# A change to a kernel

A Trainium2 kernel in raw Bass. Each change is traced through the code before it is run; then its result is given, and at the end why.

## The inputs

From the reference program:

~~~python
D_MODEL = 1024
BATCH = 1
SEQ = 512
DEPTH = 1
D_MIX = D_MODEL
HEAD_DIM = 64
RWKV_WIDTH = D_MIX // 2
SB_WIDTH = D_MIX - RWKV_WIDTH
RWKV_HEADS = RWKV_WIDTH // HEAD_DIM
SB_HEADS = SB_WIDTH // HEAD_DIM
DECAY_LORA = 64
ICLR_LORA = 64
SHIFT_COLS = 3 * RWKV_WIDTH + DECAY_LORA + ICLR_LORA
RWKV_COLS = SHIFT_COLS + RWKV_WIDTH
SB_COLS = 4 * SB_WIDTH
IN_COLS = RWKV_COLS + SB_COLS
Q_BLOCK = 128
NORM_EPS = 1e-6
GN_EPS = 64e-5
N_MIXERS = 4
CHUNK = 64
CONV_K = 5
PLE_DIM = 256
GDN_QK_HEADS = 8
GDN_V_HEADS = 16
GDN_HEAD_DIM = 128
GDN_KEY_WIDTH = GDN_QK_HEADS * GDN_HEAD_DIM
GDN_VAL_WIDTH = GDN_V_HEADS * GDN_HEAD_DIM
GDN_CONV_CH = 2 * GDN_KEY_WIDTH + GDN_VAL_WIDTH
GDN_IN = GDN_CONV_CH + GDN_VAL_WIDTH + 4 * GDN_V_HEADS
M2_D_INNER = 2 * D_MODEL
M2_HEAD_DIM = 64
M2_HEADS = M2_D_INNER // M2_HEAD_DIM
M2_GROUPS = 4
M2_HEADS_PER_GROUP = M2_HEADS // M2_GROUPS
M2_STATE = 128
M2_CONV_CH = M2_D_INNER + 2 * M2_GROUPS * M2_STATE
HG_EXPAND = 128
GLA_HEADS = 4
def setup_inputs(seed=0):
    out = dict(first_inputs(seed))
    for name, value in second_inputs(seed + 1).items():
        if name != "x":
            out[name + "_2"] = value
    return out
def setup_inputs(seed=0):
    import zlib
    import numpy as np
    out = dict(_drawn_inputs(seed))
    spreads = {}
    factors = {'decay_w2': 3.48,
     'k_k': 6.434,
     'k_a': 4.229,
     'rwkv_ln_w': 4.797,
     'rwkv_ln_b': 7.968,
     'sb_norm_g': 4.571,
     'gdn_norm_w_2': 5.218,
     'moe_b_group_2': 140.477,
     'moe_b_router_2': 18.805}
    for name, (base, spread) in spreads.items():
        noise = np.random.default_rng([zlib.crc32(name.encode()), seed]).standard_normal(out[name].shape)
        drawn = base * np.exp(spread * noise) if base else spread * noise
        out[name] = jnp.asarray(drawn.astype(out[name].dtype))
    for name, factor in factors.items():
        out[name] = (out[name] * factor).astype(out[name].dtype)
    return out
~~~

## The kernel

This version passes the check below. Parts that the changes do not touch are left out, as marked.

~~~python
from contextlib import ExitStack
import math
import numpy as np
import concourse.bass as bass
from concourse import mybir
F32 = mybir.dt.float32
BF16 = mybir.dt.bfloat16
U8 = mybir.dt.uint8
U32 = mybir.dt.uint32
I32 = mybir.dt.int32
ALU = mybir.AluOpType
ACT = mybir.ActivationFunctionType
X_AXIS = mybir.AxisListType.X
P = 128
SEQ, D = 512, 1024
NT = SEQ // P
ND = D // P
HD = 64
QB = 32
# ... lines 20 to 31 left out
LEVELS = 7
# ... lines 33 to 40 left out
    def step(self, name=None):
        self.k += 1
        if name is not None:
            self.names[name] = self.k
        n, self.owed = 1 + self.owed, 0
        return self.sem, self.unit * n
# ... lines 47 to 57 left out
    def at(self, name, i=None):
        if "steps" in self.names or "per iteration" in self.names:
            return self.sem, self.value(self.names[name], i)
        return self.sem, self.value(self.names.get(name, 1), i)
# ... lines 62 to 77 left out
def repeat(ap, n):
    return ap.unsqueeze(1).to_broadcast([ap.shape[0], n, ap.shape[1]])
def build(nc, a, out, book):
    ctx = ExitStack()
    def sb(name, shape, dt=F32):
# ... lines 83 to 91 left out
    ident = sb("ident", [P, P])
# ... lines 93 to 98 left out
    quad = sb("quad", [P, LEVELS - 1, 4, HD], U8)
# ... lines 100 to 108 left out
    ps = ctx.enter_context(nc.psum_tensor("ps", [P, 8, 512], F32))
    FIXED, FSLOTS = 4, P // 2
# ... lines 111 to 183 left out
        for name, at, n in PARAMS:
# ... lines 185 to 211 left out
    def _(pool):
# ... lines 213 to 215 left out
        def keep(out_, in_, pattern, op, base, mult):
            link(pool.affine_select(out=out_, in_=in_, pattern=pattern, compare_op=op, fill=0.0, base=base,
                                    channel_multiplier=mult))
# ... lines 219 to 221 left out
        pool.nop().then_inc(*su_pool.step("ident"))
# ... lines 223 to 236 left out
        for lv in range(LEVELS - 1):
# ... lines 238 to 259 left out
    def _(pe):
        pe.wait_ge(*su_pool.at("ident"))
        pe.wait_ge(c_in, 16)
        pe.transpose(ps[:, 1, 0:ND], crow[0:ND, :], ident[0:ND, 0:ND]).then_inc(*su_pe.step("c column"))
# ... lines 264 to 351 left out
    tok = take(NT, 3, P)
# ... lines 353 to 358 left out
    U = take(P)
    bonus = take(SEQ)
    maskQ = take(4, P)
    N_ = take(2, NT, P)
    TT_ = take(2, NT, P)
    Tc = take(2, NT, HD)
    TTc = take(2, NT, HD)
    Vc = take(2, NT, HD)
    HALF = (slice(0, HD), slice(HD, P))
    QUARTER = [slice(r * QB, r * QB + QB) for r in range(4)]
    WID = [SEQ - j * P for j in range(NT)]
    OFF = (0, 512, 1024, 896)
# ... lines 371 to 388 left out
    Q = yT[:, ND:2 * ND, :].rearrange("p k n -> p (k n)").rearrange("p (h c j t) -> p h c j t", h=2, c=NT, j=4)
    lo_pe, lo_dve, lo_act, lo_pool = steps("lora_products"), steps("lora_vector"), steps("lora_scalar"), steps("lora_pool")
    rw_pe, rw_dve, rw_act, rw_pool = steps("rwkv_products"), steps("rwkv_vector"), steps("rwkv_scalar"), steps("rwkv_pool")
# ... lines 392 to 404 left out
    def mixed_part(pe, bank, lo, hi):
        t, h, mm = bank // 2, bank % 2, None
        for i in range(lo, hi):
            k = MIX[i]
            mm = pe.matmul(ps[:, bank, :], yT[:, k, t * P:(t + 1) * P], wo1(k)[:, 512 * h:512 * h + 512], start=(i == 0), stop=(i == ND - 1))
        return mm
# ... lines 411 to 415 left out
    def _(sp):
# ... lines 417 to 428 left out
        def body(n, last):
# ... lines 430 to 436 left out
            if last:
# ... lines 438 to 442 left out
                sp.wait_ge(*rw_pe.at("sb O", n))
# ... lines 444 to 457 left out
    def _(pe):
# ... lines 459 to 480 left out
        KEPT = ["sb q", "sb k", "raw 0", "raw 1"]
        def next_products(n, lo, hi):
            for s in range(lo, hi):
                i, k = s // ND, s % ND
                w, j, name = NEXT[i]
                if k == 0 and i >= 2:
                    pe.wait_ge(*rw_act.at(KEPT[i - 2], n))
# ... lines 488 to 495 stand in the diff
            pe.wait_ge(*lo_act.end())
            pe.wait_ge(*lo_dve.end())
            pe.wait_ge(*lo_pool.end())
            pe.wait_ge(*rw_act.at("sb k", n - 1))
            for j in range(NT):
                for h in range(2):
                    r = slice(h * HD, h * HD + HD)
# ... lines 503 to 508 left out
            pe.wait_ge(*rw_act.at("raw 3", n - 1))
            pe.wait_ge(*rw2_in.at("in", n))
            for j in range(2):
                r = slice(j * HD, j * HD + HD)
# ... lines 513 to 547 left out
            for c in range(NT):
                cs = slice(c * P, c * P + P)
                if c == 1:
                    pe.wait_ge(*rw_dve.at("bonus", n))
                if c >= 2:
                    pe.wait_ge(*rw_act.at(f"tok {c - 2}", n))
                for j, src in enumerate((BK[:, 0, cs], BK[:, 1, cs], rkv[:, 2, cs])):
                    mm = pe.transpose(ps[:, 7 - c % 2, j * P:(j + 1) * P], src, ident[:])
                mm.then_inc(*rw_pe.step(f"tok {c}"))
            pe.wait_ge(*rw_act.at("sb weights 1", n))
            for c in range(NT):
                cs = slice(c * P, c * P + P)
                if c >= 2:
                    pe.wait_ge(*rw_dve.at(f"Q 1 {c - 2}", n))
                for part in range(2):
                    for h in range(2):
                        r = slice(h * HD, h * HD + HD)
                        ar = AR[r, c, :, :].rearrange("p j t -> p (j t)")
                        mm = pe.matmul(ps[:, 2 * (c % 2) + h, 256 * part:256 * part + 256], BK[r, part, cs], ar, start=True, stop=True)
                        if part:
                            mm.then_inc(*rw_pe.step(f"Q {h} {c}"))
                for h in range(2):
                    r = slice(h * HD, h * HD + HD)
# ... lines 571 to 583 stand in the diff
                    next_products(n, lo, hi)
# ... lines 585 to 592 stand in the diff
                    for h in range(2):
                        r = slice(h * HD, h * HD + HD)
# ... lines 595 to 659 stand in the diff
                    pe.wait_ge(*rw_act.at(f"RU {c - 1}", n))
                for h in range(2):
                    r = slice(h * HD, h * HD + HD)
                    mm = pe.matmul(ps[:, 0, r], Q[:, h, c, 2, :], tok[:, c, 2, r], start=(h == 0), stop=(c == 0 and h == 1), skip_group_check=True)
                if c:
# ... lines 665 to 673 left out
                for h in range(2):
                    r = slice(h * HD, h * HD + HD)
                    mm = pe.matmul(ps[:, 1, r], TT_[:, h, c, :], RU[:, r], start=True, stop=True)
                mm.then_inc(*rw_pe.step(f"U {c}"))
                fill(c, 1)
                if c < NT - 1:
                    pe.matmul(ps[:, 2, 0:P], tok[:, c, 1, :], tok[:, c, 2, :], start=True, stop=False)
                pe.wait_ge(*rw_act.at(f"U {c}", n))
                if c < NT - 1:
                    pe.matmul(ps[:, 2, 0:P], tok[:, c, 0, :], U, start=False, stop=True).then_inc(*rw_pe.step(f"S1 {c}"))
                fill(c, 2)
                for part in range(2):
                    for h in range(2):
                        r = slice(h * HD, h * HD + HD)
                        of = tok[:, c, 2, r] if part else U[:, r]
# ... lines 689 to 710 left out
    def _(act):
# ... lines 712 to 715 left out
        S = lo_act
# ... lines 717 to 723 left out
        for j in range(4):
            act.wait_ge(*lo_pe.at(f"proj {j}"))
            act.activation(mixraw[:, j, 1:SEQ + 1] if j < 3 else gpair, ps[:, FIRST[j], :], ACT.Copy).then_inc(*lo_act.step())
        QSCALE = (HD ** -0.5, 1.0)
        for j in range(2):
            act.wait_ge(*lo_pe.at(f"sb {j}"))
            act.activation(qk[:, j, :], ps[:, 5 + j, :], ACT.Copy, scale=QSCALE[j]).then_inc(*lo_act.step())
        lo_act.close()
        act.wait_ge(*lo_pool.end())
        S = rw_act
        rw_act.credit(act)
        def body(n, last):
# ... lines 736 to 753 left out
            act.activation(graw, ps[:, 7, :], ACT.Copy).then_inc(*rw_act.step("sb g"))
# ... lines 755 to 768 left out
            act.activation(vtok.rearrange("p t c -> p (t c)"), ps[:, 7, :], ACT.Copy).then_inc(*rw_act.step("sb v"))
            weights(1)
            for c in range(NT):
                act.wait_ge(*rw_pe.at(f"tok {c}", n))
                act.activation(tok[:, c, :, :].rearrange("p j t -> p (j t)"), ps[:, 7 - c % 2, 0:3 * P], ACT.Copy)\
                   .then_inc(*rw_act.step(f"tok {c}"))
# ... lines 775 to 778 left out
            for h in range(2):
                act.wait_ge(*rw_pe.at(f"A {h}", n))
                act.activation(N_[:, h, :, :].rearrange("p c t -> p (c t)"), ps[:, 4 + h, :], ACT.Copy)\
                   .then_inc(*rw_act.step(f"N {h}"))
            for lv in range(1, LEVELS):
# ... lines 784 to 794 stand in the diff
                    act.activation(osb, ps[:, 7, :], ACT.Copy).then_inc(*rw_act.step("sb O"))
                    act.activation(osq, ps[:, 7, :], ACT.Square).then_inc(*rw_act.step("sb O^2"))
            act.wait_ge(*rw_dve.at("sb sums eps", n))
            link(act.activation(osq, osq, ACT.Ln))
            act.activation(osq, osq, ACT.Exp, scale=-0.5).then_inc(*rw_act.step("sb rstd"))
            def keep(i, name):
                if last:
                    return rw_act.skip(name)
                act.wait_ge(*rw_pe.at(("sb q", "sb k", "proj 0", "proj 1", "proj 2", "projected")[i], n))
                src = ps[:, 5 + i % 2, :]
                if i < 2:
                    act.activation(qk[:, i, :], src, ACT.Copy, scale=QSCALE[i]).then_inc(*rw_act.step(name))
                elif i < 5:
# ... lines 808 to 813 stand in the diff
                act.activation(RU, ps[:, 0, 0:P], ACT.Copy).then_inc(*rw_act.step(f"RU {c}"))
                act.wait_ge(*rw_pe.at(f"U {c}", n))
# ... lines 816 to 822 stand in the diff
            act.wait_ge(*rw_dve.at("Y dev", n))
            act.activation(ysq, ysb, ACT.Square).then_inc(*rw_act.step("Y dev^2"))
            act.wait_ge(*rw_dve.at("var eps", n))
            link(act.activation(ysq, ysq, ACT.Ln))
            act.activation(ysq, ysq, ACT.Exp, scale=-0.5).then_inc(*rw_act.step("rstd"))
            keep(5, "raw 3")
# ... lines 829 to 834 left out
    def _(pool):
# ... lines 836 to 839 left out
        S = lo_pool
        link(pool.memset(TT_[HALF[1], :, :, HALF[0]], 0.0))
# ... lines 842 to 847 left out
        pool.tensor_copy(mask_by[:], ident[:]).then_inc(*lo_pool.step())
        def identity(S):
            pool.tensor_tensor(TTc.rearrange("p h c t -> p (h c) t"), repeat(identc[:], 2 * NT), repeat(ones[:, 0:HD], 2 * NT), ALU.mult)\
# ... lines 851 to 853 left out
        S = rw_pool
        rw_pool.credit(pool)
        def body(n, last):
# ... lines 857 to 863 left out
            for h in range(2):
                pool.wait_ge(*rw_dve.at(f"T {h} {LEVELS - 2}", n))
# ... lines 866 to 872 left out
    def _(dve):
# ... lines 874 to 879 left out
        S = lo_dve
# ... lines 881 to 895 left out
        S = rw_dve
        rw_dve.credit(dve)
        def body(n, last):
# ... lines 899 to 906 left out
            def softplus(h):
# ... lines 908 to 910 left out
                of = [spl[h][:, OFF[j]:OFF[j] + WID[j]] for j in range(NT)]
                link(dve.tensor_tensor(wt[:, h, 2 * P:3 * P], of[2][:, P:2 * P], of[3], ALU.add))
                dve.tensor_tensor(wt[:, h, 0:P], of[1][:, P:2 * P], of[2][:, 0:P], ALU.add).then_inc(*rw_dve.step())
                dve.tensor_tensor(wt[:, h, P:2 * P], of[1][:, 2 * P:3 * P], wt[:, h, 2 * P:3 * P], ALU.add)\
                   .then_inc(*rw_dve.step(f"sb sums {h}"))
            for j in (1, 0, 2):
                if j == 1:
                    dve.wait_ge(*lo_act.end())
                dve.wait_ge(*rw_act.at(f"raw {j}", n - 1))
# ... lines 920 to 925 left out
            dve.wait_ge(*rw_act.at("raw 3", n - 1))
# ... lines 927 to 955 left out
            for c in range(NT):
                for h in range(2):
                    dve.wait_ge(*rw_pe.at(f"Q {h} {c}", n))
                    dve.tensor_tensor(Q[:, h, c, :, :].rearrange("p j t -> p (j t)"), ps[:, 2 * (c % 2) + h, :],
                                      maskQ.rearrange("p j t -> p (j t)"), ALU.mult).then_inc(*rw_dve.step(f"Q {h} {c}"))
            dve.wait_ge(*rw_pool.at("identity", n - 1))
            dve.wait_ge(*rw_dve.last())
            for h in range(2):
                hold(dve).then_inc(*rw_dve.step())
                for q in HALF:
                    dve.copy_predicated(TTc[q, h, :, :], repeat(quad[q, 0, 0, :], NT), Q[q, h, :, 0, q]).then_inc(*rw_dve.step(f"T {h} 0"))
# ... lines 967 to 974 stand in the diff
            for lv in range(1, LEVELS):
# ... lines 976 to 986 stand in the diff
                if lv == 2:
                    dve.wait_ge(*rw_act.at("sb sigmoid", n))
                    dve.tensor_tensor(sgs, sgs, graw, ALU.mult).then_inc(*rw_dve.step())
                if lv == 5:
                    dve.wait_ge(*rw_pe.at("sb O sums", n))
                    dve.wait_ge(*rw_act.at("sb O^2", n))
                    dve.tensor_scalar(osq, ps[:, 0, :], 1.0 / HD, NORM_EPS, ALU.mult, ALU.add).then_inc(*rw_dve.step("sb sums eps"))
            for c in range(NT - 1):
                dve.wait_ge(*rw_pe.at(f"S1 {c}", n))
                for r in HALF:
                    if c == 0:
                        dve.tensor_scalar(S0[r, r], ps[r, 2, r], fac[r, 1, c:c + 1], None, ALU.mult).then_inc(*rw_dve.step("S0 1"))
                        continue
                    dve.tensor_tensor(S1[r, :], ps[r, 2, r], S0[r, r], ALU.add).then_inc(*rw_dve.step(f"S1 {c}"))
                if c:
                    dve.wait_ge(*rw_dve.at(f"S1 {c}", n))
                    for r in HALF:
# ... lines 1004 to 1032 left out
    def _(sp):
        after(sp, STICK)
        sp.dma_start(grow, flat("final_g").to_broadcast([P, D])).then_inc(o1_g, 16)
    @runs("tensor")
    def _(pe):
        def finished(t):
            for h in range(2):
                mixed_part(pe, 2 * t + h, 6, ND).then_inc(*o1_pe.step(f"y {t} {h}"))
        def turn_x(t):
            pe.wait_ge(*o1_dve.at(f"x {t}"))
            for k in range(ND):
                mm = pe.transpose(ps[:, 2 * t + k // 4, P * (k % 4):P * (k % 4) + P], xtok[:, t, k * P:(k + 1) * P], ident[:])
            mm.then_inc(*o1_pe.step(f"x^T {t}"))
        mixed_part(pe, 0, 3, 6)
        mixed_part(pe, 1, 0, 6)
        after(pe, STICK)
# ... lines 1049 to 1055 stand in the diff
        mixed_part(pe, 7, 0, 6)
        turn_x(2)
        finished(3)
        pe.wait_ge(wab_in, 16)
        for t in range(NT - 1):
            gate_columns(pe, t)
# ... lines 1062 to 1064 left out
    def _(act):
        def keep_xT(t):
            act.wait_ge(*o1_pe.at(f"x^T {t}"))
            act.activation(hT[:, :, t * P:(t + 1) * P], ps[:, 2 * t:2 * t + 2, :].rearrange("p b (k c) -> p (b k) c", k=4), ACT.Copy)\
# ... lines 1069 to 1170 left out
    def across(m):
        for e in range(2):
            to, of = QUARTER[2 * e:2 * e + 2][::1 if m % 4 < 2 else -1]
# ... lines 1174 to 1177 left out
    PLACE = {j: k for k, j in enumerate(ORDER)}
    @runs("sync")
    def _(sp):
# ... lines 1181 to 1185 left out
        sp.dma_start(alog, flat("gdn_a_log_2").to_broadcast([P, 32])).then_inc(ab_in, 16)
        sp.dma_start(dtb, flat("gdn_dt_bias_2").to_broadcast([P, 32])).then_inc(ab_in, 16)
        sp.dma_start(nw, flat("gdn_norm_w_2").to_broadcast([P, P])).then_inc(ab_in, 16)
# ... lines 1189 to 1192 left out
        for d in range(2):
            rows = gate_rows.flatten().rearrange("(a n) -> a n", a=1)[:, 48 * d * SEQ:(48 * d + 2) * SEQ]
            sp.dma_start(XD[:, 2 * d:2 * d + 2, :].rearrange("p b t -> p (b t)"), rows.to_broadcast([P, 2 * SEQ])).then_inc(gr_in.sem, 16)
# ... lines 1196 to 1200 left out
        def gate_sums_in(n):
            for d in range(2):
                at = slice((48 * d + 2 * n) * SEQ, (48 * d + 2 * n + 2) * SEQ) if isinstance(n, int) else bass.ds(n * 2 * SEQ + 48 * SEQ * d, 2 * SEQ)
                rows = gate_rows.flatten().rearrange("(a n) -> a n", a=1)[:, at]
                sp.dma_start(XD[:, 2 * d:2 * d + 2, :].rearrange("p b t -> p (b t)"), rows.to_broadcast([P, 2 * SEQ])).then_inc(*gr_in.step("in"))
# ... lines 1206 to 1223 left out
    def _(pe):
# ... lines 1225 to 1255 left out
        def z_part(s, t, ks=range(ND)):
            if t == 0 and ks[0] == 0:
                pe.wait_ge(*(gz_in.at("in", s.ago.i) if s.ago else (gz0_in, 16)))
                pe.wait_ge(*s.dve.at("norm eps 0", s.i))
                pe.wait_ge(*s.dve.at("norm eps 1", s.i))
            for k in ks:
                mm = pe.matmul(ps[:, 4 if t < 2 else 1, 256 * (t % 2):256 * (t % 2) + 256], hT[:, k, t * P:(t + 1) * P],
                               wz[:, k, :], start=(k == 0), stop=(k == ND - 1))
            if t % 2 and ks[-1] == ND - 1:
                mm.then_inc(*s.pe.step("z half" if t == 1 else "z"))
# ... lines 1266 to 1276 left out
        def solved(s, st):
            cc = blocks(st)
            if st == 0:
                pe.wait_ge(*s.ago.dve.at(f"T 1 {LEVELS - 1}", s.ago.i))
# ... lines 1281 to 1297 left out
        def attended(s, st):
            cc = blocks(st)
            pe.wait_ge(*s.act.at(f"v' {st}", s.i))
            if st:
                pe.wait_ge(*s.dve.at(f"o {st - 1}", s.i))
            if st == 1:
                pe.wait_ge(*s.dve.at("attention 2", s.i))
            for b in range(4):
                mm = pe.matmul(ps[:, 1, b * P:(b + 1) * P], attnT[:, cc[b // 2], b, :], vn[:, b, :], start=True, stop=True)
            mm.then_inc(*s.pe.step(f"o {st}"))
# ... lines 1308 to 1336 left out
        def k_tokens(s):
            pe.wait_ge(*s.act.at("z raw 0", s.i))
# ... lines 1339 to 1353 left out
        def levels(s, scan):
            for lv in range(1, LEVELS):
                top, joined = lv == LEVELS - 1, lv == LEVELS - 2
                for st in range(3):
                    if st < 2:
# ... lines 1359 to 1364 left out
                        if top:
                            for m in (0, 2, 1, 3, 4, 6, 5, 7):
                                to, of = HALF if m % 4 < 2 else HALF[::-1]
                                mm = pe.matmul(small(3 * g, m)[to, :], Nn[of, 2 * g + m // 4, m % 4, to], TTgc[of, g, m, :], start=True, stop=True)
                        elif joined:
                            for m in (0, 2, 1, 3, 4, 6, 5, 7):
                                for to, _, of, cols in across(m):
                                    mm = pe.matmul(small(3 * g, m)[to, cols], Nn[of, 2 * g + m // 4, m % 4, to], TTgc[of, g, m, cols], start=True, stop=True)
                        else:
                            for m in range(8):
                                for q in HALF:
                                    mm = pe.matmul(small(3 * g, m)[q, :], Nn[q, 2 * g + m // 4, m % 4, q], TTgc[q, g, m, :], start=True, stop=True)
                        mm.then_inc(*s.pe.step(f"V {g} {lv}"))
                        if top:
                            pe.wait_ge(*s.act.at(("k tokens", "v tokens")[g], s.i))
                            pe.nop().then_inc(admitted, 1)
                            for m in (0, 2, 1, 3, 4, 6, 5, 7):
                                q = HALF[m % 4 // 2]
                                mm = pe.matmul(small((4, 7)[g], m)[q, :], TTgc[q, g, m, :], ident[q, q], start=True, stop=True)
                            mm.then_inc(*s.pe.step(f"Tt {g} {lv}"))
                    if st == 0 and lv == 1:
                        z_part(s, 2, range(3))
# ... lines 1387 to 1397 stand in the diff
                        if not top:
                            pe.wait_ge(*s.dve.at(f"turned {g} {lv}", s.i))
                        pe.nop().then_inc(admitted, 1)
                        for m in (0, 2, 1, 3, 4, 6, 5, 7):
                            if joined:
                                for to, own, _, cols in across(m):
                                    mm = pe.matmul(small(3 * g + 2, m)[to, cols], Tgc[to, g, m, own], Vgc[to, g, m, cols], start=True, stop=True)
                            else:
                                for q in (HALF[m % 4 // 2],) if top else HALF:
# ... lines 1407 to 1412 left out
                if lv == 1:
                    z_part(s, 2, range(3, ND))
# ... lines 1415 to 1501 left out
    def _(act):
        def link(ins, S, name=None):
# ... lines 1504 to 1506 left out
        S = ab_act
# ... lines 1508 to 1517 left out
        def gate_sums():
            act.wait_ge(*ab_pe.at("rows"))
            for d in range(2):
                r = slice(32 * d, 32 * d + 32)
                act.activation(gcT[r, :], ps[r, 2 + d, :], ACT.Copy).then_inc(*S.step("rows"))
# ... lines 1523 to 1552 left out
        def keep_v(s, st):
# ... lines 1554 to 1556 left out
            act.activation(fl(vn), ps[:, 0, :], ACT.Copy).then_inc(*s.act.step(f"v' {st}"))
# ... lines 1558 to 1564 left out
        def identity(s):
            act.wait_ge(*s.dve.at("unit 0", s.i))
            act.wait_ge(*s.dve.at("unit 1", s.i))
            act.activation(Tgc.rearrange("p g m t -> p (g m) t"), repeat(identc[:], 16), ACT.Copy).then_inc(*s.act.step("identity"))
        def keep_v_tokens(s, c, d):
            act.wait_ge(*s.pe.at("v tokens", s.i))
            for b in (2 * d, 2 * d + 1):
                at = 256 * (c % 2) + P * (b % 2)
                act.activation(vtb[:, c, b, :], ps[:, 7 - c // 2, at:at + P], ACT.Copy, scale=pcg[:, 1, c, b:b + 1]).then_inc(*s.act.step("v tokens"))
        def place_T(s):
            for g in range(2):
                act.wait_ge(*s.dve.at(f"T {g} {LEVELS - 2}", s.i))
                for q in HALF:
                    act.activation(TTg[q, 2 * g:2 * g + 2, :, q].rearrange("p c b t -> p (c b) t"), TTgc[q, g, :, :], ACT.Copy).then_inc(*s.act.step("T placed"))
        def keep_z(s, half):
# ... lines 1580 to 1582 left out
            act.activation(zr[:, 2 * half:2 * half + 2, :].rearrange("p t c -> p (t c)"), ps[:, (4, 1)[half], :], ACT.Copy)\
               .then_inc(*s.act.step(f"z raw {half}"))
# ... lines 1585 to 1597 left out
        def keep_y(s, e, ago):
# ... lines 1599 to 1603 left out
            act.activation(yT[:, k, :], ps[:, 3 + e, :], ACT.Copy).then_inc(*s.act.step(f"{kind}y {e}"))
        def levels(s, scan):
# ... lines 1606 to 1608 left out
            act.activation(qkc, cv[:, 0:2, :], ACT.Copy).then_inc(*s.act.step("q k"))
            for lv in range(1, LEVELS):
                for g in range(2):
                    act.wait_ge(*s.pe.at(f"V {g} {lv}", s.i))
                    act.activation(Vgc[:, g, :, :].rearrange("p m t -> p (m t)"), ps[:, 3 * g, :], ACT.Copy).then_inc(*s.act.step(f"V {g} {lv}"))
                    if lv == LEVELS - 1:
                        act.wait_ge(*s.pe.at(f"Tt {g} {lv}", s.i))
                        act.activation(Tgc[:, g, :, :].rearrange("p m t -> p (m t)"), ps[:, (4, 7)[g], :], ACT.Copy).then_inc(*s.act.step(f"T {g} {lv}"))
# ... lines 1617 to 1624 left out
                if lv == 3:
                    act.wait_ge(*s.pe.at("k tokens", s.i))
                    act.activation(ktok.rearrange("p c t -> p (c t)"), ps[:, 4, :], ACT.Copy).then_inc(*s.act.step("k tokens"))
# ... lines 1628 to 1716 left out
    def _(dve):
        def link(ins, S, name=None):
# ... lines 1719 to 1721 left out
        S = ab_dve
# ... lines 1723 to 1767 left out
        def convolve(s, j):
            raw = ps[:, 6 + PLACE[j] % 2, :]
            dve.wait_ge(*s.act.at(f"centre {j}", s.i))
            for w in (1, 3, 0, 4):
                off = w - TAPS // 2
                to = slice(max(0, -off), SEQ - max(0, off))
                of = slice(max(0, off), SEQ - max(0, -off))
# ... lines 1775 to 1792 left out
        def triangle(s, c):
            dve.wait_ge(*s.pe.at("k k", s.i))
            dve.wait_ge(*s.act.at(f"D {c}", s.i))
            for b in range(4):
                dve.scalar_tensor_tensor(out=Nn[:, c, b, :], in0=XD[:, b, c * P:c * P + P], scalar=pcg[:, 2, c, b:b + 1],
                                         in1=ps[:, 5, c * P:(c + 1) * P], op0=ALU.mult, op1=ALU.mult).then_inc(*s.dve.step(f"N {c}"))
# ... lines 1799 to 1836 left out
        def z_clamped(s):
            for half in range(2):
                dve.wait_ge(*s.ago.act.at(f"z raw {half}", s.ago.i))
# ... lines 1840 to 1849 left out
        def z_weighted(s):
            dve.wait_ge(*s.dve.at("silu z", s.i))
            z8 = zg.rearrange("p c (e t) -> p (c e) t", e=2)
            dve.tensor_tensor(z8, z8, repeat(nw, 8), ALU.mult).then_inc(*s.dve.step("z weighted"))
# ... lines 1854 to 1870 left out
        def attention(s, c, of):
            dve.wait_ge(*of.act.at(f"D {c}", of.i))
            dve.wait_ge(*of.dve.at("qk masked", of.i))
            for d in range(2):
                dve.tensor_tensor(attnT[:, c, 2 * d:2 * d + 2, :], XD[:, 2 * d:2 * d + 2, c * P:c * P + P],
                                  repeat(qkm[:, c, d, :], 2), ALU.mult).then_inc(*s.dve.step(f"attention {c}"))
# ... lines 1877 to 1880 left out
        def put_blocks(s, g, lv):
# ... lines 1882 to 1884 left out
            if lv < LEVELS - 2:
                dve.wait_ge(*s.dve.at(f"T {g} {lv}", s.i))
                dve.transpose(Tgc[:, g, :, :].rearrange("p m t -> p (m t)"), TTgc[:, g, :, :].rearrange("p m t -> p (m t)"))\
                   .then_inc(*s.dve.step(f"turned {g} {lv + 1}"))
        k_, q_, v0, v1 = ORDER
        def first_level(s, g):
            dve.wait_ge(*s.dve.at("silu 2", s.i))
            dve.wait_ge(*s.act.at("identity", s.i))
            dve.wait_ge(*s.dve.at(f"N {2 * g + 1}", s.i))
            hold(dve).then_inc(*s.dve.step())
            for q in HALF:
                dve.copy_predicated(Tgc[q, g, :, :].rearrange("p (c b) t -> p c b t", c=2), first_block[q, :, :].unsqueeze(1).to_broadcast([HD, 2, 4, HD]),
                                    Nn[q, 2 * g:2 * g + 2, :, q]).then_inc(*s.dve.step(f"turned {g} 1"))
            dve.wait_ge(*s.dve.at(f"turned {g} 1", s.i))
            dve.transpose(TTgc[:, g, :, :].rearrange("p m t -> p (m t)"), Tgc[:, g, :, :].rearrange("p m t -> p (m t)")).then_inc(*s.dve.step(f"T {g} 0"))
        def levels(s, scan):
# ... lines 1901 to 1908 left out
            for lv in range(1, LEVELS):
                for g in range(2):
# ... lines 1911 to 1914 left out
                    for d in range(2):
                        q, b0 = HALF[d], slice(2 * d, 2 * d + 2)
                        dve.tensor_copy(TTg[q, 2 * g:2 * g + 2, b0, HALF[1 - d]], tiles4(ps[:, 3 * g + 2, :])[q, :, b0, :]).then_inc(*s.dve.step(f"T {g} {lv}"))
# ... lines 1918 to 2030 left out
    both = take(NT, NEXP)
    cnt, starts, held_by, key, pos, big, code = [take(NEXP) for _ in range(7)]
    iota = take(P)
    slot_rank, slot_fixed = take(P), take(FSLOTS)
# ... lines 2035 to 2066 left out
    o2_pe, o2_dve, o2_act, o2_pool = steps("out2_products"), steps("out2_vector"), steps("out2_scalar"), steps("out2_pool")
# ... lines 2068 to 2078 left out
    def weights(b, j, lane, of=piece):
# ... lines 2080 to 2086 left out
    def layernorm(dve, act_steps, S, t, which, name, eps, halves, parts=1):
# ... lines 2088 to 2110 left out
    def _(sp):
# ... lines 2112 to 2128 left out
        for w in range(2):
            for dst, name in ((lng, "ln_g_2"), (lnb, "ln_b_2")):
                sp.dma_start(dst[:, w, :], flat(name)[:, w * D:(w + 1) * D].to_broadcast([P, D])).then_inc(ln_in, 16)
# ... lines 2132 to 2211 left out
    def _(act):
        def keep_xT(t):
            act.wait_ge(*o2_pe.at(f"x^T {t}"))
            act.activation(hT[:, :, t * P:(t + 1) * P], ps[:, 2 * t:2 * t + 2, :].rearrange("p b (k c) -> p (b k) c", k=4), ACT.Copy)\
# ... lines 2216 to 2236 left out
        act.activation(dd, dd, ACT.Exp).then_inc(*o2_act.step("exp experts"))
        o2_act.close()
    @runs("gpsimd")
    def _(pool):
        after(pool, GDN)
# ... lines 2242 to 2252 stand in the diff
        pool.wait_ge(*o2_pool.last())
        pool.memset(held_by[:, 0:FIXED], float(FSLOTS)).then_inc(*o2_pool.step("constants"))
        pool.wait_ge(*o2_pe.at(f"h {NT - 1}"))
        pool.memset(xg, 0.0).then_inc(*o2_pool.step("token rows zeroed"))
        o2_pool.close()
# ... lines 2258 to 2267 left out
        S = of_tile("dve", i)
# ... lines 2269 to 2273 left out
        S = of_tile("dve", i)
# ... lines 2275 to 2280 left out
        S = of_tile("dve", i)
# ... lines 2282 to 2287 left out
    def _(dve):
# ... lines 2289 to 2308 left out
        dve.wait_ge(*o2_pool.at("constants"))
# ... lines 2310 to 2426 left out
        S = ex["dve"]
# ... lines 2428 to 2462 left out
        def column(dst, src, S, made=None):
# ... lines 2464 to 2479 left out
        S = ex0["pool"]
# ... lines 2481 to 2495 left out
        S = ex["pool"]
# ... lines 2497 to 2513 left out
        def projection(b, j, groups, of=piece):
# ... lines 2515 to 2531 left out
        S = ex0["pe"]
# ... lines 2533 to 2559 left out
        S = ex["pe"]
# ... lines 2561 to 2580 left out
    def _(act):
        def turned(b, S, name):
            for c in range(2):
                act.activation(xgT[:, b, 4 * c:4 * c + 4, :].rearrange("p k t -> p (k t)"), ps[:, c, :], ACT.Copy).then_inc(*S.step(name))
# ... lines 2585 to 2588 left out
        def tile(b, i):
# ... lines 2590 to 2593 left out
            act.activation(hgT[:, b, :, :].rearrange("p f t -> p (f t)"), ps[:, 4, 0:2 * P], ACT.Copy).then_inc(*S.step(f"h^T {b}"))
# ... lines 2595 to 2604 left out
        S = ex["act"]
# ... lines 2606 to 2691 left out
    def _(act):
# ... lines 2693 to 2698 left out
        act.activation(pT, ps[:, 0:2, :], ACT.Copy).then_inc(*fin_act.step("p^T"))
# ... lines 2700 to 2810 left out
~~~

## The check

Each version is built for the chip and then run in the instruction-level simulator with its race detector on. The run must end, and the outputs must be finite and agree with the reference within bounds. A version can fail by a data race, a semaphore race, a deadlock, NaN or inf, wrong values, a read of memory that it has not written, or a refusal by the build. The simulator fills memory that was never written with NaN and refuses most reads of bytes that still belong to an earlier tile.

## Change 1, to the kernel above

~~~diff
--- before.py
+++ after.py
@@ -488,8 +488,8 @@
                 mm = pe.matmul(ps[:, 5 + i % 2, :], w[:, k, j, :], hT[:, k, :], start=(k == 0), stop=(k == ND - 1))
                 if k == ND - 1:
                     mm.then_inc(*rw_pe.step(name))
-        SLOT = [0, 2, 4, 6, 8]
-        AMONG = (0, 1, 2, 2, 2, 3, 4, 5, 6)
+        AMONG = 14
+        SLOT = [14, 16, 18, 19, 21, 23, 25, 26, 28, 30, 31, 32, 34, 36, 37, 38, 40]
         rw_pe.credit(pe)
         def body(n, last):
             rw_pe.begin(n)
@@ -571,13 +571,10 @@
                     mm = pe.matmul(ps[:, 4 + h, cs], AR[r, c, 0, :], BK[r, 0, cs], start=True, stop=True)
                     if c == NT - 1:
                         mm.then_inc(*rw_pe.step(f"A {h}"))
-            pe.wait_ge(*rw_dve.at(f"Q 1 {NT - 1}", n))
-            for h in range(2):
-                pe.wait_ge(*rw_act.at(f"N {h}", n))
             def flipped(h, name):
                 q = HALF[0]
                 for c in range(NT):
-                    mm = pe.matmul(ps[q, (2, 7)[h], c * HD:(c + 1) * HD], TTc[q, h, c, :], ident[q, q], start=True, stop=True)
+                    mm = pe.matmul(ps[q, 7, 256 * h + c * HD:256 * h + (c + 1) * HD], TTc[q, h, c, :], ident[q, q], start=True, stop=True)
                 mm.then_inc(*rw_pe.step(name))
             def among_levels(lo, hi):
                 if not last:
@@ -585,8 +582,9 @@
                     return
                 if lo == 0:
                     pe.wait_ge(o1_in, 16 * ND)
-                mixed_part(pe, 5, AMONG[lo], AMONG[hi])
-                if hi == ND:
+                for e in range(12 * lo // AMONG, 12 * hi // AMONG):
+                    mixed_part(pe, 5 + e // 6, e % 6, e % 6 + 1)
+                if hi == AMONG:
                     rw_pe.skip(NEXT[0][2])
             def attended(js):
                 for j in js:
@@ -595,65 +593,84 @@
                         mm = pe.matmul(ps[r, 7, j * P:SEQ], vtok[:, j, r], wt[:, h, OFF[j]:OFF[j] + WID[j]], start=(j == 0),
                                        stop=(j == NT - 1))
                 return mm
+            def straight(h, k):
+                return ps[:, 1 + h, k * HD:(k + 1) * HD]
+            def crossed(h, k):
+                return ps[:, 3 + h, k * HD:(k + 1) * HD]
+            attended((0, 1))
             if not last:
                 pe.wait_ge(*sb_in.at("in", n))
+            pe.wait_ge(*rw_dve.at(f"Q 1 {NT - 1}", n))
+            for h in range(2):
+                pe.wait_ge(*rw_act.at(f"N {h}", n))
             among_levels(0, 2)
             for lv in range(1, LEVELS):
                 top, joined = lv == LEVELS - 1, lv == LEVELS - 2
                 for h in range(2):
                     pe.wait_ge(*rw_dve.at(f"T {h} {lv - 1}", n))
                     pe.nop().then_inc(admitted, 1)
-                    for c in range(NT):
-                        if top:
-                            mm = pe.matmul(ps[HALF[0], 1 + 3 * h, c * HD:(c + 1) * HD], N_[HALF[1], h, c, HALF[0]], TTc[HALF[1], h, c, :], start=True, stop=True)
-                        elif joined:
+                    if not top and not joined:
+                        for k in range(2):
+                            for q, o in (HALF, HALF[::-1]):
+                                pe.matmul(straight(h, k)[q, :], N_[q, h, k, q], TTc[q, h, k, :], start=True, stop=True)
+                                mm = pe.matmul(crossed(h, k)[o, :], N_[q, h, k + 2, q], TTc[q, h, k + 2, :], start=True, stop=True)
+                    else:
+                        for c in range(NT):
+                            if top:
+                                mm = pe.matmul(straight(h, c)[HALF[0], :], N_[HALF[1], h, c, HALF[0]], TTc[HALF[1], h, c, :], start=True, stop=True)
+                                continue
                             for to, of in (QUARTER[0:2], QUARTER[2:4]):
-                                mm = pe.matmul(ps[to, 1 + 3 * h, c * HD + QB:(c + 1) * HD], N_[of, h, c, to], TTc[of, h, c, QB:HD], start=True, stop=True)
-                        else:
-                            for q in HALF:
-                                mm = pe.matmul(ps[q, 1 + 3 * h, c * HD:(c + 1) * HD], N_[q, h, c, q], TTc[q, h, c, :], start=True, stop=True)
+                                mm = pe.matmul(straight(h, c)[to, QB:HD], N_[of, h, c, to], TTc[of, h, c, QB:HD], start=True, stop=True)
                     mm.then_inc(*rw_pe.step(f"V {h} {lv}"))
                     if top:
                         flipped(h, f"T {h} {lv}")
-                if lv < 3:
-                    mm = attended((0, 1) if lv == 1 else (2, 3))
-                    if lv == 2:
-                        mm.then_inc(*rw_pe.step("sb O"))
+                if lv == 1:
+                    attended((2, 3)).then_inc(*rw_pe.step("sb O"))
+                elif lv < 5:
+                    among_levels(2 * lv - 1, 2 * lv)
                 if lv == 5:
                     pe.wait_ge(*rw_act.at("sb O^2", n))
                     pe.matmul(ps[:, 0, :], pairs[:], osq, start=True, stop=True).then_inc(*rw_pe.step("sb O sums"))
+                    among_levels(9, 10)
                 if top:
-                    among_levels(6, 7)
+                    among_levels(12, 13)
                 for h in range(2):
                     pe.wait_ge(*rw_act.at(f"T {h} {lv}" if top else f"V {h} {lv}", n))
                     if not top:
                         pe.wait_ge(*rw_dve.at(f"turned {h} {lv}", n))
                     pe.nop().then_inc(admitted, 1)
-                    for c in range(NT):
-                        if joined:
+                    if not top and not joined:
+                        for k in range(2):
+                            for q, o in (HALF, HALF[::-1]):
+                                pe.matmul(straight(h, k + 2)[q, :], Tc[q, h, k, :], Vc[q, h, k, :], start=True, stop=True)
+                                mm = pe.matmul(crossed(h, k + 2)[o, :], Tc[q, h, k + 2, :], Vc[q, h, k + 2, :], start=True, stop=True)
+                    else:
+                        for c in range(NT):
+                            if top:
+                                mm = pe.matmul(crossed(h, c)[HALF[0], :], Tc[HALF[0], h, c, :], Vc[HALF[0], h, c, :], start=True, stop=True)
+                                continue
                             for to in QUARTER[::2]:
-                                mm = pe.matmul(ps[to, 3 + 3 * h, c * HD + QB:(c + 1) * HD], Tc[to, h, c, 0:QB], Vc[to, h, c, QB:HD], start=True, stop=True)
-                        else:
-                            for q in HALF[0:1] if top else HALF:
-                                mm = pe.matmul(ps[q, 3 + 3 * h, c * HD:(c + 1) * HD], Tc[q, h, c, :], Vc[q, h, c, :], start=True, stop=True)
+                                mm = pe.matmul(crossed(h, c)[to, QB:HD], Tc[to, h, c, 0:QB], Vc[to, h, c, QB:HD], start=True, stop=True)
                     mm.then_inc(*rw_pe.step(f"TT {h} {lv}"))
-                if lv in (3, 4, 5):
-                    among_levels(lv - 1 if lv < 5 else 4, lv if lv < 5 else 6)
-            among_levels(7, ND)
+                if lv < 5:
+                    among_levels(2 * lv, 2 * lv + 1)
+                if lv == 5:
+                    among_levels(10, 12)
+            among_levels(13, AMONG)
             for h in range(2):
                 pe.wait_ge(*rw_dve.at(f"T {h} {LEVELS - 1}", n))
                 pe.wait_ge(*rw_pool.at(f"TT {h}", n))
             pe.wait_ge(*rw_dve.at("sb sums eps", n))
             def fill(c, slot):
+                at = 4 * c + slot
                 if last:
-                    for s in range(ND + 8 * c + SLOT[slot], ND + 8 * c + SLOT[slot + 1]):
+                    for s in range(SLOT[at], SLOT[at + 1]):
                         if s % ND == ND - 1:
                             rw_pe.skip(NEXT[s // ND][2])
-                    at = 4 * c + slot
                     for e in range(12 * at // 16, 12 * (at + 1) // 16):
-                        mixed_part(pe, (6, 3)[e // 6], e % 6, e % 6 + 1)
+                        mixed_part(pe, 3 + e // 6, e % 6, e % 6 + 1)
                 else:
-                    next_products(n, ND + 8 * c + SLOT[slot], ND + 8 * c + SLOT[slot + 1])
+                    next_products(n, SLOT[at], SLOT[at + 1])
             for c in range(NT):
                 cs = slice(c * P, c * P + P)
                 if c:
@@ -784,11 +801,15 @@
                 for h in range(2):
                     q = HALF[0] if lv == LEVELS - 1 else slice(0, P)
                     act.wait_ge(*rw_pe.at(f"V {h} {lv}", n))
-                    act.activation(Vc[q, h, :, :].rearrange("p c t -> p (c t)"), ps[q, 1 + 3 * h, 0:NT * HD], ACT.Copy)\
-                       .then_inc(*rw_act.step(f"V {h} {lv}"))
+                    if lv < LEVELS - 2:
+                        act.activation(Vc[:, h, :, :].rearrange("p (g c) t -> p g (c t)", g=2), ps[:, 1 + h:4 + h:2, 0:P], ACT.Copy)\
+                           .then_inc(*rw_act.step(f"V {h} {lv}"))
+                    else:
+                        act.activation(Vc[q, h, :, :].rearrange("p c t -> p (c t)"), ps[q, 1 + h, 0:NT * HD], ACT.Copy)\
+                           .then_inc(*rw_act.step(f"V {h} {lv}"))
                     if lv == LEVELS - 1:
                         act.wait_ge(*rw_pe.at(f"T {h} {lv}", n))
-                        act.activation(Tc[q, h, :, :].rearrange("p c t -> p (c t)"), ps[q, (2, 7)[h], 0:NT * HD], ACT.Copy)\
+                        act.activation(Tc[q, h, :, :].rearrange("p c t -> p (c t)"), ps[q, 7, 256 * h:256 * h + 256], ACT.Copy)\
                            .then_inc(*rw_act.step(f"T {h} {lv}"))
                 if lv == 3:
                     act.wait_ge(*rw_pe.at("sb O", n))
@@ -808,6 +829,7 @@
                     act.activation(mixraw[:, i - 2, 1:SEQ + 1], src, ACT.Copy).then_inc(*rw_act.step(name))
                 else:
                     act.activation(gpair, src, ACT.Copy).then_inc(*rw_act.step(name))
+            keep(0, "sb q")
             act.wait_ge(*rw_dve.at("silu g", n))
             for c in range(NT):
                 act.wait_ge(*rw_pe.at(f"RU {c}", n))
@@ -816,7 +838,8 @@
                 if c:
                     act.wait_ge(*rw_pe.at(f"Y {c - 1}", n))
                 act.activation(U, ps[:, 1, 0:P], ACT.Copy).then_inc(*rw_act.step(f"U {c}"))
-                keep(c, ("sb q", "sb k", "raw 0", "raw 1")[c])
+                if c < NT - 1:
+                    keep(c + 1, ("sb k", "raw 0", "raw 1")[c])
             act.wait_ge(*rw_pe.at(f"Y {NT - 1}", n))
             act.activation(ysb, ps[:, 7, :], ACT.Copy).then_inc(*rw_act.step("Y"))
             keep(4, "raw 2")
@@ -967,8 +990,13 @@
             def turned(lv):
                 for h in range(2):
                     dve.wait_ge(*rw_dve.at(f"T {h} {lv - 1}", n))
-                    dve.transpose(Tc[:, h, :, :].rearrange("p c t -> p (c t)"), TTc[:, h, :, :].rearrange("p c t -> p (c t)"))\
-                       .then_inc(*rw_dve.step(f"turned {h} {lv}"))
+                    if lv == LEVELS - 2:
+                        dve.transpose(Tc[:, h, :, :].rearrange("p c t -> p (c t)"), TTc[:, h, :, :].rearrange("p c t -> p (c t)"))\
+                           .then_inc(*rw_dve.step(f"turned {h} {lv}"))
+                        continue
+                    for to, of, g in ((slice(0, P), slice(0, P), 0), (HALF[0], HALF[1], 1), (HALF[1], HALF[0], 1)):
+                        dve.transpose(Tc[to, h, 2 * g:2 * g + 2, :].rearrange("p c t -> p (c t)"),
+                                      TTc[of, h, 2 * g:2 * g + 2, :].rearrange("p c t -> p (c t)")).then_inc(*rw_dve.step(f"turned {h} {lv}"))
             turned(1)
             dve.wait_ge(*rw_act.at("sigmoid g", n))
             link(dve.tensor_tensor(sg, sg, gpair, ALU.mult), "silu g")
@@ -976,11 +1004,15 @@
                 for h in range(2):
                     dve.wait_ge(*rw_pe.at(f"TT {h} {lv}", n))
                     hold(dve).then_inc(*rw_dve.step())
-                    if lv < LEVELS - 1:
-                        dve.copy_predicated(TTc[:, h, :, :], repeat(quad[:, lv, 0, :], NT), ps[:, 3 + 3 * h, 0:NT * HD].rearrange("p (c t) -> p c t", c=NT))\
+                    if lv < LEVELS - 2:
+                        dve.copy_predicated(TTc[:, h, :, :].rearrange("p (g c) t -> p g c t", g=2),
+                                            quad[:, lv, 0, :].unsqueeze(1).unsqueeze(1).to_broadcast([P, 2, 2, HD]),
+                                            ps[:, 1 + h:4 + h:2, P:2 * P].rearrange("p g (c t) -> p g c t", c=2)).then_inc(*rw_dve.step(f"T {h} {lv}"))
+                    elif lv < LEVELS - 1:
+                        dve.copy_predicated(TTc[:, h, :, :], repeat(quad[:, lv, 0, :], NT), ps[:, 3 + h, 0:NT * HD].rearrange("p (c t) -> p c t", c=NT))\
                            .then_inc(*rw_dve.step(f"T {h} {lv}"))
                     else:
-                        dve.tensor_copy(TT_[HALF[0], h, :, HALF[1]], ps[HALF[0], 3 + 3 * h, 0:NT * HD].rearrange("p (c t) -> p c t", c=NT))\
+                        dve.tensor_copy(TT_[HALF[0], h, :, HALF[1]], ps[HALF[0], 3 + h, 0:NT * HD].rearrange("p (c t) -> p c t", c=NT))\
                            .then_inc(*rw_dve.step(f"T {h} {lv}"))
                 if lv < LEVELS - 2:
                     turned(lv + 1)
@@ -1049,7 +1081,6 @@
         finished(0)
         mixed_part(pe, 2, 0, 6)
         finished(1)
-        mixed_part(pe, 4, 0, 6)
         finished(2)
         turn_x(0)
         turn_x(1)
@@ -1387,11 +1418,11 @@
                     if st == 0 and joined:
                         z_part(s, 3, range(2))
                     if st == 1 and top:
-                        z_part(s, 3, range(4, ND))
+                        z_part(s, 3, range(6, ND))
                     if st:
                         g = st - 1
                         if g == 1 and joined:
-                            z_part(s, 3, range(2, 4))
+                            z_part(s, 3, range(2, 6))
                         pe.wait_ge(*s.act.at(f"T {g} {lv}" if top else f"V {g} {lv}", s.i))
                         if scan and lv == 1 and g == 0:
                             pe.wait_ge(*s.act.at(f"qS {NT - 1}", s.i))
@@ -2242,11 +2273,12 @@
         for j in range(EPG):
             pool.memset(desc[:, j:j + 1], float(EPG - j)).then_inc(*o2_pool.step())
         pool.iota(iota, [[1, P]], base=0, channel_multiplier=0, allow_small_or_imprecise_dtypes=True).then_inc(*o2_pool.step())
-        for base, n in ((0, 96 // 8), (96, 32 // 8)):
-            pool.iota(slot_rank[:, base:base + 8 * n].rearrange("p (a b) -> p a b", b=8), [[1, n], [n, 8]], base=base, channel_multiplier=0,
+        for at, base, step in ((64, 0, 24), (0, 8, 24), (32, 16, 24), (96, 96, 8)):
+            pool.iota(slot_rank[:, at:at + 32].rearrange("p (e j) -> p e j", j=4), [[1, 8], [step, 4]], base=base, channel_multiplier=0,
                       allow_small_or_imprecise_dtypes=True).then_inc(*o2_pool.step())
-        pool.iota(slot_fixed.rearrange("p (a b) -> p a b", b=8), [[1, FSLOTS // 8], [FSLOTS // 8, 8]], base=0, channel_multiplier=0,
-                  allow_small_or_imprecise_dtypes=True).then_inc(*o2_pool.step())
+        for at, base in ((0, 0), (32, 8)):
+            pool.iota(slot_fixed[:, at:at + 32].rearrange("p (e j) -> p e j", j=4), [[1, 8], [16, 4]], base=base, channel_multiplier=0,
+                      allow_small_or_imprecise_dtypes=True).then_inc(*o2_pool.step())
         pool.iota(tok8, [[P, 2 * NT]], base=-NOROW, channel_multiplier=1, allow_small_or_imprecise_dtypes=True).then_inc(*o2_pool.step())
         pool.iota(pidx, [[0, 1]], base=0, channel_multiplier=1, allow_small_or_imprecise_dtypes=True).then_inc(*o2_pool.step())
         pool.memset(held_by, 0.0).then_inc(*o2_pool.step())
~~~

### Trace

1. Hunks, in order.
 - `AMONG`/`SLOT`: 14 filler steps before the chunk scan, 16 slots from 14 to 40 in it.
 - PE solve: N/Q waits move below `attended((0, 1))` (bank 7). `flipped` moves from banks (2, 7) to bank 7 halves. V/TT products move to banks 1 to 4 (`straight`, `crossed`). Last-trip mixing uses banks 5, 6, then 3, 4.
 - ACT: V read from banks 1+h and 3+h, T from bank 7 halves, `keep(0)` moved ahead of the chunk loop, the others shifted by one.
 - DVE: `turned` crosses halves for chunks 2 and 3; `copy_predicated` reads two banks.
 - Output phase: `mixed_part(pe, 4, 0, 6)` removed.
 - GDN `z_part` ranges change.
 - Pool iotas for `slot_rank` and `slot_fixed` change.

2. Filler steps, non-last trip. Steps 0 to 13 run among the levels: i=0 on bank 5 for s=0..7, i=1 on bank 6 for s=8..13. The calls are (0,2), then lv 1 (2,3), lv 2 (3,4) and (4,5), lv 3 (5,6) and (6,7), lv 4 (7,8) and (8,9), lv 5 (9,10) and (10,12), top (12,13), end (13,14). They are contiguous. `SLOT` continues 14 to 40 over 17 entries, so `at + 1` reaches 16. Coverage is complete.

3. Do the kept products deadlock? s=16 is in `fill(0, 1)` and waits for ACT "sb q", now done before `RU 0`. s=24 is in at=5 (23..24), i.e. `fill(1, 1)`, and waits for "sb k", which ACT keeps after U 0; its product ended at s=15 in at=0. s=32 is in at=11 and waits for "raw 0", kept after U 1, whose product ended at s=23 in at=5. "raw 1" ends at s=31 in `fill(2, 2)`, and ACT takes it after U 2. No cycle.

4. Last trip mixing. `12 * lo // 14` to `12 * hi // 14` telescopes over 0..12, six products each for banks 5 and 6. `fill` telescopes over 12 for banks 3 and 4. Bank 4 is therefore done, which matches the removed `mixed_part(pe, 4, 0, 6)`. Banks 3 and 4 are free after the waits on `T {h} 6`.

5. Crossed layout. For k+2, block q goes to partitions o in V; `Tc[HALF[0]]` comes from `TTc[HALF[1]]` and the reverse, so Tc and Vc both hold block o on partitions q. The TT product goes to `crossed(h, k + 2)[o]`, which puts block o back on its own partitions. `ps[:, 1 + h:4 + h:2, P:2 * P]` gives banks 1+h and 3+h, columns 128..255, matching `straight(h, 2..3)` and `crossed(h, 2..3)`. ACT reads columns 0..127 of both. At lv 5 `turned` is straight and V/TT use four chunks of banks 1+h and 3+h. Values hold.

6. Ordering of banks 1 to 4. V at lv waits for `T {h} {lv-1}`, so DVE has left banks 1+h and 3+h. TT waits for ACT's V copy. Heads use disjoint banks: 1, 3 and 2, 4. The first V comes after `Q 1 3` and both N. Closed.

7. `attended((0, 1))` now comes before the N waits. It writes `ps[r, 7, ...]`. Who last read bank 7? ACT `tok 2` reads `ps[:, 7 - c % 2, 0:3 * P]`, bank 7. PE's waits between the tok transposes and here are "bonus" from DVE, `tok 0`, `tok 1`, "sb weights 1" (which ACT makes before the toks), and `Q 1 0`, `Q 1 1` from DVE. The old N waits implied tok 2, since ACT issues N after it. On the printed lines nothing orders ACT's tok 2 read before this write. An indirect order could only come from the left-out DVE lines 927 to 955. So this is a likely race on bank 7, resting partly on unseen lines.

8. `flipped` at top. PE order at lv 6: V 0 6, `flipped(0, "T 0 6")` writing `ps[0:64, 7, 0:256]`, a wait on `T 1 5`, V 1 6, then `flipped(1, "T 1 6")` writing `ps[0:64, 7, 256:512]`. ACT order: wait V 0 6, copy, wait `T 0 6`, then `ps[q, 7, 256 * h:256 * h + 256]` with h=0, i.e. a read of bank 7 partitions 0..63.
 Does anything hold `flipped(1)` until that read ends? PE's wait on ACT's `T 0 6` stands only after the head loop, before TT. DVE's `T 1 5` depends on TT 1 5, not on ACT's T 0 6 read. Nothing orders them. The columns are disjoint, but the Trainium skill's PSUM page says two engines on one bank and 32-partition quadrant at the same time collide even at disjoint columns, and the guard must be by bank and quadrant. The former banks 2 and 7 kept them apart. This is an unordered bank conflict on every trip, with all deciding lines printed.

9. Step counts. Non-last, "sb q" is stepped at s=7, inside lv 4, between V 1 4 and TT 0 4. In the last trip `rw_pe.skip` comes only at `hi == AMONG`, after TT 1 6. Before, both fell at (7, 8). If one name table serves both trips, the waits on `TT 0 4` through `TT 1 6` are off by one in one of them. The bookkeeping is in left-out lines, so this stays open.

10. Remaining places. The removed `mixed_part(pe, 4, 0, 6)` is covered by step 4. GDN `z_part` for t=3 covers 0..1, 2..5, 6..7, all of ND, in order. `slot_rank`: starts 64, 0, 32, 96 with 32 columns each cover 128; bases 0, 8, 16 with step 24 cover ranks 0..95 once, and 96 with step 8 covers 96..127. `slot_fixed`: bases 0 and 8, step 16, cover 0..63. Both are permutations of the old sets; their users are left out.

11. Weighing. The bank 7 conflict between PE's `flipped(1)` and ACT's read of T 0 is certain in the absence of an order. The tok 2 overwrite in step 7 would be met earlier if unseen lines do not order it, and is also a data race. The counting question in step 9 would add mis-met waits. The forecast is a data race on PSUM bank 7.

Verdict before the run: it fails with a data race (chance of passing: 10 in 100).

### Result

The version failed with a data race.

~~~text
PsumBankConflict: PSUM bank conflict (core 0): PE WRITE(ps) and the earlier Activation READ(ps) both use PSUM bank 7, partitions 0-31, and nothing orders them: the earlier instruction is Activation instruction #71 and engine PE is only synchronized with Activation instructions through #70.
Prior Instruction I-11334 : ACT Activation wait:S[rwkv_products]>=R[Activation_tmp_11331] out=[dt.float32@arena_set+12548:[[20480, 128], [1, 384]]] in=[dt.float32@ps_set+3584:[[4096, 128], [1, 384]], 0, 1, 0] func=ActivationFunctionType.Copy  update:S[rwkv_scalar]++1
Current Instruction I-840 :  PE Matmult out=[dt.float32@ps_set+3584:[[4096, 64], [1, 512]]] in=[dt.float32@xtok_set:[[4096, 128], [1, 512]], dt.float32@xtok_set+3584:[[4096, 128], [1, 64]]] start_tensor_calc=True stop_tensor_calc=False tile_size=(128, 64) tile_position=(0, 0) 
~~~

## Trying a fix

Step 7 found it: PE #840 is the first matmul of `attended((0, 1))` in bank 7; ACT #71 is the 384-column `tok 2` read, and PE knows only #70, `tok 1`. A wait on `tok 2` is owed. Step 8's missing order and step 9's displaced `skip` need mending too.

~~~diff
--- before.py
+++ after.py
@@ -585,5 +585,5 @@
                 for e in range(12 * lo // AMONG, 12 * hi // AMONG):
                     mixed_part(pe, 5 + e // 6, e % 6, e % 6 + 1)
-                if hi == AMONG:
+                if hi == ND:
                     rw_pe.skip(NEXT[0][2])
             def attended(js):
@@ -598,4 +598,5 @@
             def crossed(h, k):
                 return ps[:, 3 + h, k * HD:(k + 1) * HD]
+            pe.wait_ge(*rw_act.at(f"tok {NT - 2}", n))
             attended((0, 1))
             if not last:
@@ -624,4 +625,6 @@
                     mm.then_inc(*rw_pe.step(f"V {h} {lv}"))
                     if top:
+                        if h:
+                            pe.wait_ge(*rw_act.at(f"T 0 {lv}", n))
                         flipped(h, f"T {h} {lv}")
                 if lv == 1:
~~~

PE now starts bank 7 after ACT's `tok 2` read, and `flipped(1)` after the `T 0 6` read. Both reads need only earlier PE products, so no cycle arises. `hi == ND` is met once, in the call (7, 8), where the other trips step "sb q", so the names count alike. The skip rests on the usual meaning of left-out bookkeeping, and the new slot orders have unseen users; these are the remaining risks. Chance of passing: 85 in 100.

The patched version passed the check.

The run confirms that the patched version passes; it was not run on a chip. The `tok 2` wait cures the fault. It gives up `attended((0, 1))` running beside that copy, and the second wait gives up `flipped(1)` beside ACT's `T 0 6` copy. No run tested that wait or `hi == ND` alone. By the printed lines of step 8 the second wait is owed, though no run shows the fault. Whether `hi == ND` is needed is not proven: the mend of the `skip` is a guess at left-out bookkeeping.

## Why change 1 failed

Before the change, the wait `pe.wait_ge(*rw_act.at(f"N {h}", n))` stood before every `attended` product. ACT issues its N copies after all four `tok` copies, so that wait covered them too.

The deciding rule is the one in the Trainium skill's PSUM page: two engines on one bank and quadrant need a semaphore between them. That page measures wrong reads and an error status for such collisions. Here the product can also overwrite bytes not yet copied, so on a chip the copy could be wrong.

The trace in hindsight. Step 7 decided it, and its reading holds. Step 11 listed the `flipped` conflict first but said that the `tok 2` overwrite would be met earlier, and it was. Step 7 left an indirect order open on left-out DVE lines; the message settles that none exists.

Step 8's conflict was never reached by a run, since the patched version already orders it. The lines it quotes are all printed. Step 9's mismatch rested on left-out bookkeeping; the patched version moves the `skip`, so no run shows whether the old place would have failed.

To carry over. When an instruction is moved above a wait in a raw semaphore kernel, list every earlier access by another engine to the PSUM banks and quadrants it touches that the wait covered, including accesses covered only because they come earlier in the waited engine's queue. Check that another wait still orders each of them before the moved instruction.
